# A change to a kernel

A Trainium2 kernel in Tile. Each change is traced through the code before it is run; then its result is given, and at the end why.

## The inputs

From the reference program:

~~~python
D_MODEL = 2048
BATCH = 1
SEQ = 256
DEPTH = 1
DEC_BATCH = 8
DEC_SEQ = 4
PAST_LEN = 2048
PAGE_SIZE = 128
LRU_WIDTH = D_MODEL // 2
LRU_BLOCKS = 8
LRU_BS = LRU_WIDTH // LRU_BLOCKS
LRU_C = 8.0
CONV_W = 4
GLA_HEADS = 4
GLA_DK = D_MODEL // 4 // GLA_HEADS
GLA_DV = D_MODEL // 2 // GLA_HEADS
GLA_RANK = 16
GLA_TAU = 16.0
GLA_CHUNK = 64
MLSTM_HEADS = 4
MLSTM_WIDTH = D_MODEL // 2
MLSTM_DH = MLSTM_WIDTH // MLSTM_HEADS
MLSTM_QKV_BS = 4
MLSTM_NB = MLSTM_WIDTH // MLSTM_QKV_BS
MLSTM_CHUNK = 64
D_FF = 4 * D_MODEL
N_BRANCH = 3
EPS = 1e-6
SPLIT_SIZES = (LRU_WIDTH, GLA_HEADS * GLA_DK, GLA_HEADS * GLA_DK, GLA_HEADS * GLA_DV, GLA_RANK,
               GLA_HEADS * GLA_DV, MLSTM_WIDTH, MLSTM_WIDTH, 2 * MLSTM_HEADS, N_BRANCH * D_MODEL)
D_IN = (LRU_WIDTH + 2 * GLA_HEADS * GLA_DK + 2 * GLA_HEADS * GLA_DV + GLA_RANK
        + 2 * MLSTM_WIDTH + 2 * MLSTM_HEADS + N_BRANCH * D_MODEL)
kernel_name = 'hybrid_rglru_gla_mlstm_decoder_step'
~~~

The reference program's inputs, by name, type and shape:

~~~text
x_prompt: float32 [1, 256, 2048]
x_sample: float32 [8, 4, 2048]
c_prompt: float32 [1, 2048]
c_sample: float32 [8, 2048]
state_lru_h: float32 [1, 8, 1024]
state_lru_conv: float32 [1, 8, 3, 1024]
state_gla: float32 [1, 8, 4, 128, 256]
state_mlstm_C: float32 [1, 8, 4, 256, 256]
state_mlstm_n: float32 [1, 8, 4, 256]
state_mlstm_m: float32 [1, 8, 4]
state_mlstm_conv: float32 [1, 8, 3, 1024]
w_ada: float32 [1, 2048, 12288]
b_ada: float32 [1, 12288]
g_norm1: float32 [1, 2048]
g_norm2: float32 [1, 2048]
w_in: float32 [1, 2048, 12312]
lru_conv_w: float32 [1, 4, 1024]
lru_conv_b: float32 [1, 1024]
lru_w_a: float32 [1, 8, 128, 128]
lru_b_a: float32 [1, 1024]
lru_w_x: float32 [1, 8, 128, 128]
lru_b_x: float32 [1, 1024]
lru_lam: float32 [1, 1024]
gla_w_g2: float32 [1, 16, 512]
gla_b_g: float32 [1, 512]
gla_g_norm: float32 [1, 256]
ml_conv_w: float32 [1, 4, 1024]
ml_conv_b: float32 [1, 1024]
ml_w_q: float32 [1, 256, 4, 4]
ml_w_k: float32 [1, 256, 4, 4]
ml_w_v: float32 [1, 256, 4, 4]
ml_b_if: float32 [1, 8]
ml_g_norm: float32 [1, 256]
w_br_lru: float32 [1, 1024, 2048]
w_br_gla: float32 [1, 1024, 2048]
w_br_ml: float32 [1, 1024, 2048]
w_out: float32 [1, 2048, 2048]
w_ff1: float32 [1, 2048, 8192]
w_ff2: float32 [1, 8192, 2048]
g_final: float32 [2048]
~~~

## The kernel

This version passes the check below. Parts that the changes do not touch are left out, as marked.

~~~python
import math
from contextlib import ExitStack, nullcontext
import concourse.bass as bass
import concourse.tile as tile
from concourse import mybir
from concourse._compat import with_exitstack
F32 = mybir.dt.float32
F32R = mybir.dt.float32r
AF = mybir.ActivationFunctionType
ALU = mybir.AluOpType
AX = mybir.AxisListType
P = 128
D = 2048
KT = D // P
NP = 256
# ... lines 16 to 18 left out
N = NP + NS
EPS = 1e-6
BIG = 3.4028235e38
SH1, SC1, GT1, SH2, SC2, GT2 = range(6)
F16 = mybir.dt.float16
BF16 = mybir.dt.bfloat16
I32 = mybir.dt.int32
CONSTS = [("ident", 128), ("eye", 32), ("bcol", 8), ("smask", 32), ("slo", 32),
          ("glo", 128), ("causal", 128), ("bdm", 128), ("hsel", 4), ("head", 4), ("half", 2)]
PARAMS = [("bada", 96), ("g1", 16), ("g2", 16), ("gf", 16),
          ("lcw", 32), ("lcb", 8), ("mcw", 32), ("mcb", 8), ("ba", 8), ("bx", 8), ("lam", 8), ("bg", 4), ("gn", 2), ("mn", 2),
          ("h0", 64), ("bi", 1), ("bf", 1), ("m0", 8),
          ("wq", 32), ("wk", 32), ("wv", 32), ("wk4", 128)]
def _offsets(spec):
    off, at = {}, 0
    for n, w in spec:
        off[n] = (at, w)
        at += w
    return off, at
COFF, CW = _offsets(CONSTS)
# ... lines 39 to 41 left out
def trunk(ctx, tc, io):
    nc = tc.nc
    PSUM = bass.MemoryType.PSUM
    V, S, G, T, Q = nc.vector, nc.scalar, nc.gpsimd, nc.tensor, nc.sync
    cp = ctx.enter_context(tc.tile_pool(name="cp", bufs=1))
    big = ctx.enter_context(tc.tile_pool(name="big", bufs=1))
    wp = ctx.enter_context(tc.tile_pool(name="wp", bufs=3))
    sp = ctx.enter_context(tc.tile_pool(name="sp", bufs=2))
    pm = ctx.enter_context(tc.tile_pool(name="pm", bufs=4, space=PSUM))
    px = ctx.enter_context(tc.tile_pool(name="px", bufs=2, space=PSUM))
    pi = ctx.enter_context(tc.tile_pool(name="pi", bufs=1, space=PSUM))
    pa = ctx.enter_context(tc.tile_pool(name="pa", bufs=1, space=PSUM))
    ring = ctx.enter_context(tc.tile_pool(name="ring", bufs=1))
    ctx.enter_context(tc.manual_schedule(engines={mybir.EngineType.SP}))
    uid = [0]
    def nm(s):
        uid[0] += 1
        return f"{s}_{uid[0]}"
    def slot(i, dt=F32):
        return big.tile([P, 8, N], dt, tag=f"s{i}", name=nm(f"s{i}"))
    def flat(t):
        return t.rearrange("p a n -> p (a n)")
    def misc():
        return px.tile([P, 512], F32, tag="px", name=nm("px"))
    def longp():
        return pi.tile([P, 512], F32, tag="pi", name=nm("pi"))
    def sc(shape, tag, bufs=2):
        return sp.tile(shape, F32, tag=tag, name=nm(tag), bufs=bufs)
    con = cp.tile([P, CW], F32, tag="con", name="con")
    par = cp.tile([P, PW], F32, tag="par", name="par")
    first = 144
    G.dma_start(par[:, 0:first], io["par"][:, 0:first])
    def C(n):
        a, w = COFF[n]
        return con[:, a:a + w]
    def Pm(n):
        a, w = POFF[n]
        return par[:, a:a + w]
# ... lines 80 to 85 stand in the diff
        return sp.tile([P, N], F32, tag=f"r_{n}", name=nm("row"), bufs=1)
    def t288(dt=F32):
        return sp.tile([P, N], dt, tag="t288", name=nm("t288"), bufs=5)
    def resets(t, val, one, step):
        G.memset(t, one)
        G.memset(t[:, 0:NP:step], val)
        G.memset(t[:, NP:N:TS], val)
        return t
    def head_bcast(p, r, w=N):
        def f(h):
            T.matmul(p[:, 0:w], ident[:, 32 * h:32 * h + 1].to_broadcast([P, P]), r[:, 0:w], start=True, stop=True)
        return f
    at = {"raw": (None,), "hi": (None,), "lo": (None,), "n": 0}
    bufs = {"raw": 3, "hi": 3, "lo": 3}
    def weight_tile(kind):
        i = at[kind][at["n"] % len(at[kind])]
        dt = F32 if kind == "raw" else F32R
        if i is None:
            return wp.tile([P, 1024], dt, tag=kind, name=nm(kind), bufs=bufs[kind])
        if i == "st":
            return sp.tile([P, 1028], dt, tag="st", name=nm("st"), bufs=2)[:, 0:1024]
        return flat(slot(i, dt))[:, 0:1024]
    def weight_tiles():
        at["n"] += 1
        return [weight_tile(n) for n in ("raw", "hi", "lo")]
    def stream(w, blk, act, kt, evac, g0=0, width=512, ahead=True, k0=0, kg=2, behind=None, banks=None):
        nm_t = width // P
        pss = banks or [pm.tile([P, 512], F32, tag="mm", name=nm("mm")) for _ in range(nm_t)]
        for g in range(k0 // kg, kt // kg):
            with tc.high_priority() if ahead else nullcontext():
                raw, hi, lo = (t.rearrange("p (k m) -> p k m", k=kg) for t in weight_tiles())
                Q.dma_start(raw, w[blk, g0 + g].rearrange("p (k m) -> p k m", k=kg))
                pace["hi"] = S.activation(hi, raw, AF.Copy)
                with tc.issue_after(behind.ins) if behind and g == 0 else nullcontext():
                    pace["lo"] = V.tensor_tensor(out=lo, in0=raw, in1=hi.bitcast(F32), op=ALU.subtract)
            def part(m, kk, i):
                k = kg * g + kk
                ps, ms = pss[m][:, :N], slice(m * P, (m + 1) * P)
                xh, xl = act(k)
                w, x = ((hi, xh), (hi, xl), (lo, xh))[i]
                pace["last"] = T.matmul(ps, w[:, kk, ms], x, start=k == k0 and i == 0, stop=k == kt - 1 and i == 2)
            if behind and g == 0:
                for i in range(3):
                    for kk in range(kg):
                        for m in range(nm_t):
                            with tc.issue_after(pace["last"].ins) if pace["last"] else nullcontext():
                                part(m, kk, i)
                yield
                continue
            if behind and g == 1:
                for m in range(nm_t):
                    for kk in range(kg):
                        for i in range(2):
                            with tc.issue_after(pace["last"].ins):
                                part(m, kk, i)
            for m in range(nm_t):
                for kk in range(kg):
                    for i in range(2 if behind and g == 1 else 0, 3):
                        part(m, kk, i)
# ... lines 145 to 150 stand in the diff
        pace.update(every=p.split(), n=-skip)
    def run(gen):
        for _ in gen:
            if pace["every"]:
                if pace["n"] >= 0:
                    step(pace["every"][pace["n"] % len(pace["every"])])
                pace["n"] += 1
            for g in list(side):
                with tc.high_priority(), ExitStack() as behind:
                    for e in ("last", "lo", "hi", "prod"):
                        behind.enter_context(tc.issue_after(pace[e].ins))
                    if next(g, side) is side:
                        side.remove(g)
    side = []
    def beside(g):
        side.append(g)
        return g
    def finish(g):
        while g in side:
            if next(g, side) is side:
                side.remove(g)
    ct, th9 = (t288()[:, 0:KT * 9].rearrange("p (k c) -> p k c", k=KT) for _ in range(2))
    Q.dma_start(ct, io["ct"])
    S.activation(th9, ct, AF.Tanh, scale=0.5)
# ... lines 175 to 178 left out
    def words(a, i, dt):
        return a.bitcast(dt).rearrange("p (a two) -> p a two", two=2)[:, :, i]
    silp = cp.tile([P, KT * 32], BF16, tag="silp", name="silp")
    def silu_parts():
        o = silp.rearrange("p (k c) -> p k c", c=32)
        cols = KT * 9
        r, q = (t288()[:, 0:cols] for _ in range(2))
        G.memset(silp, 0.0)
        c3 = lambda a: a.rearrange("p (k c) -> p k c", k=KT)
        V.tensor_copy(o[:, :, 0:9], c3(words(silc[:, 0:cols], 1, BF16)))
        V.tensor_tensor(out=r, in0=silc[:, 0:cols], in1=words(silc[:, 0:cols], 1, BF16), op=ALU.subtract)
        V.tensor_copy(o[:, :, 9:18], c3(words(r, 1, BF16)))
        V.tensor_tensor(out=q, in0=r, in1=words(r, 1, BF16), op=ALU.subtract)
        V.tensor_copy(o[:, :, 18:27], c3(q))
    mod = cp.tile([P, 6, KT, 9], F32, tag="mod", name="mod")
    modf = mod.rearrange("p j k c -> p (j k c)")
    bada = Pm("bada").rearrange("p (j k) -> p j k", j=6)
    def by_feature(ps, h, n):
        t = t288()[:, 0:n]
        V.transpose(t, ps[:, 256 * h:256 * h + n])
        return t.rearrange("p (m c) -> p m c", c=32)
    slots = {"ids": (None,), "n": 1, "queue": Q}
    halves_of = {}
    def raw_tile():
        i = slots["ids"][slots["n"] % len(slots["ids"])]
        slots["n"] += 1
        if i is None:
            return [ring.tile([P, 2048], F32, tag="ag", name=nm("ag"))]
        if i in ("xh", "xl"):
            if i not in halves_of:
                halves_of[i] = flat(big.tile([P, KT, N], F32, tag=i, name=nm(i)))[:, 0:4096].rearrange("p (i m) -> p i m", i=2), [0, 1]
# ... lines 210 to 212 left out
        if i == "st":
            return [sp.tile([P, 1028], F32, tag="st", name=nm("st"), bufs=2)[:, 0:1024] for _ in range(2)]
        if i == "uh":
            return [sp.tile([P, 2048], F16, tag="uh", name=nm("uh"), bufs=3).bitcast(F32) for _ in range(2)]
        return [flat(slot(i))[:, 0:2048]]
    def cond_product(name, load, each, cols, stat, finish, kt=KT):
        acc_ = []
        def products(raw, q):
            if not acc_:
                acc_.append(pa.tile([P, 512], F32, tag="pa", name=nm("pa")))
            ps = acc_[0]
            for i in range(each):
                k = each * q + i
                n = each // len(raw)
                views = [raw[i // n][:, cols * (i % n):cols * (i % n) + cols]] if n else raw
                w = cols // len(views)
                for h, v in enumerate(views):
                    v = v.rearrange("p (m j f) -> p j m f", j=4, f=32)
                    for j in range(4):
                        pace["prod"] = T.matmul(ps[32 * j:32 * j + 32, h * w // 4:(h + 1) * w // 4], stat(k), v[:, j],
                                                start=k == 0 and h == 0, stop=k == kt - 1, skip_group_check=True)
        def end():
            hs = range(-(-cols // 1024))
            with tc.high_priority():
                pvs = [by_feature(acc_[0], h, min(256, cols // 4 - 256 * h)) for h in hs]
            for h in hs:
                with tc.high_priority():
                    finish(h, pvs[h])
        n = kt // each
        for q in range(n):
            def ld(q=q):
                raw = raw_tile()
                load(raw, q)
                return raw
            yield name, ld, lambda raw, q=q: products(raw, q), end if q == n - 1 else None
    high = {"ids": (None,), "n": 0}
    def high_tile():
        i = high["ids"][high["n"] % len(high["ids"])]
        high["n"] += 1
        if i is None:
            return sp.tile([P, 2048], F16, tag="uh", name=nm("uh"), bufs=3)
        if "xl" not in high:
            high["xl"] = flat(big.tile([P, KT, N], F32, tag="xl", name=nm("xl")))[:, 0:4096].bitcast(F16)
        return high["xl"][:, 2048 * i:2048 * i + 2048]
    def cond_parts(name, load, each, finish):
        acc_ = []
        def parts(u, ks):
            e = [[sc([P, 1], "ue", 12) for _ in range(2)] for _ in u]
            for (w, h, c), (t, scale) in zip(u, e):
                S.activation(h, w, AF.Abs, accum_out=t)
                V.tensor_scalar(t.bitcast(I32), t.bitcast(I32), 0x7F800000, None, ALU.bitwise_and)
                V.tensor_scalar(t, t, 2.0 ** -86, 2.0 ** -14, ALU.max, ALU.mult)
                V.tensor_scalar(scale.bitcast(I32), t.bitcast(I32), -1, 254 << 23, ALU.mult, ALU.add)
                yield
            for (w, h, c), (t, scale), k in zip(u, e, ks):
                S.activation(h, w, AF.Copy, scale=scale)
                S.activation(c, silp[:, 32 * k:32 * k + 32], AF.Copy, scale=t)
                V.scalar_tensor_tensor(words(w, 0, F16), w, scale, h, ALU.mult, ALU.subtract)
                yield
        def products(u, q):
            if not acc_:
                acc_.append(pa.tile([P, 512], F32, tag="pa", name=nm("pa")))
            ps = acc_[0]
            for _ in u[1]:
                pass
            for i, (w, h, c) in enumerate(u[0]):
                a = 0 if each == 2 else 256 * i
                for n, v in enumerate((h, words(w, 0, F16))):
                    v = v.rearrange("p (m j f) -> p j m f", j=4, f=32)
                    for j in range(4):
                        pace["prod"] = T.matmul(ps[32 * j:32 * j + 32, a:a + 256], c, v[:, j], start=q == i == n == 0,
                                                stop=q == KT // each - 1 and n == 1, skip_group_check=True)
        def end():
            for h in range(3 - each):
                with tc.high_priority():
# ... lines 288 to 292 left out
        for q in range(KT // each):
            def ld(q=q):
                raw = raw_tile()
                load(raw, q)
                w = raw if len(raw) == 2 else [raw[0][:, 0:1024], raw[0][:, 1024:2048]]
                h = high_tile()
                u = [(w[i], h[:, 1024 * i:1024 * i + 1024], sp.tile([P, 32], BF16, tag="uc", name=nm("uc"), bufs=6)) for i in range(2)]
                return u, parts(u, [each * q + (i if each == 2 else 0) for i in range(2)])
            yield name, ld, lambda u, q=q: products(u, q), end if q == KT // each - 1 else None
    def ada_finish(kind, n=8):
        def finish(h, pv):
            r = slice(n * h, n * h + n)
            o = mod[:, kind, r, :]
            V.tensor_tensor(out=o, in0=pv[:, :, 0:9], in1=bada[:, kind, r].unsqueeze(2).to_broadcast([P, n, 9]), op=ALU.add)
            if kind in (SC1, SC2):
                gg = Pm("g1" if kind == SC1 else "g2")
                V.scalar_tensor_tensor(o, o, 1.0, gg[:, r].unsqueeze(2).to_broadcast([P, n, 9]), ALU.add, ALU.mult)
        return finish
    wada = {k: io["wada"][i] for i, k in enumerate((GT1, SH2, SC2, GT2))}
    def silu_c(k):
        return silc[:, 9 * k:9 * k + 32]
    def ada(kind):
        def load(raw, k):
            if len(raw) == 2:
                for h in range(2):
                    slots["queue"].dma_start(raw[h], wada[kind][h, k])
            else:
                slots["queue"].dma_start(raw[0].rearrange("p (h m) -> p h m", h=2), wada[kind][:, k].rearrange("h p m -> p h m"))
        return cond_product(kind, load, 1, 2048, silu_c, ada_finish(kind))
    def ada_half(name, kind, h, parts=False):
        def load(raw, q):
            for i, r in enumerate(raw):
                n = 2 // len(raw)
                a = 2 * q + n * i
                slots["queue"].dma_start(r.rearrange("p (k m) -> p k m", k=n), wada[kind][h, a:a + n].rearrange("k p m -> p k m"))
        if parts:
            return cond_parts(name, load, 2, lambda _, pv: ada_finish(kind)(h, pv))
        return cond_product(name, load, 2, 1024, silu_c, lambda _, pv: ada_finish(kind)(h, pv))
    def ada_quarter(kind, h):
        def load(raw, q):
            n = 2048 // len(raw)
            for i, r in enumerate(raw):
                Q.dma_start(r, io["wq"][int(kind == SH1), h, q, :, n * i:n * i + n])
        return cond_product(f"{'sh' if kind == SH1 else 'sc'}{h}", load, 4, 512, silu_c, lambda _, pv: ada_finish(kind, 4)(h, pv))
    def shift_product(name, dst, base, each, step):
        nb = 2 * len(dst)
        def load(raw, q):
            for i in range(each):
                k = each * q + i
                w = io["win"][base:base + nb, k // 2, :, 512 * (k % 2):512 * (k % 2) + 512]
                Q.dma_start(raw[0][:, 512 * nb * i:512 * nb * (i + 1)].rearrange("p (b m) -> p b m", b=nb), w.rearrange("b p m -> p b m"))
        def add(d, o, last):
            while last in side:
# ... lines 346 to 351 left out
        def end(h, pv):
            o = sc([P, 8, 9], "cor")
            V.tensor_copy(o, pv[:, :, 0:9])
            shifts.append(beside(add(dst[h], o, shifts[-1] if shifts else None)))
        return cond_product(name, load, each, 512 * nb, lambda k: modf[:, (SH1 * KT + k) * 9:(SH1 * KT + k) * 9 + 32], end, 4)
    done = set()
    held = []
    shifts = []
    def units():
# ... lines 361 to 368 left out
        for h in range(2):
            yield from ada_half(f"sj{h}", SH2, h, h == 1)
        for h in range(2):
            yield from ada_half(f"sm{h}", SC2, h, h == 1)
        for h in range(2):
            yield from ada_half(f"gt{h}", GT2, h, h == 1)
    left = units()
    also = {}
    def load_one():
        u = next(left, None)
        if u:
            held.append((u[0], u[1](), u[2], u[3]))
# ... lines 381 to 384 left out
    def visit(n=99):
        evaluate()
        for _ in range(min(n, len(held))):
            name, raw, products, end = held.pop(0)
            products(raw)
            if end:
                done.add(name)
                if name == "gt0":
                    late.append(end)
                else:
                    end()
    def step(cs):
        for c in cs:
            if c == "L":
                load_one()
            elif c == "E":
                evaluate()
            elif c == "C":
                with tc.issue_after(pace["hi"].ins), tc.issue_after(pace["lo"].ins):
                    next((0 for u in held if len(u[1]) == 2 and next(u[1][1], 1) is None), 0)
            elif c in "VF":
                with tc.high_priority(), tc.issue_after(pace["last"].ins):
# ... lines 407 to 415 left out
    def sumsq(ps, x, k, s):
        if k == 0:
            S.activation(s, x, AF.Square)
            return
        sq = t288()
        pace["sq"] = S.activation(sq, x, AF.Square)
# ... lines 422 to 424 left out
        elif k == KT - 3:
            pair.append(sq)
        elif k == KT - 2:
            V.tensor_tensor(out=sq, in0=sq, in1=pair.pop(), op=ALU.add)
        if k in (KT - 4, KT - 2, KT - 1):
            pace["sum"] = T.matmul(ps[:, :N], ones, sq, start=k == KT - 4, stop=k == KT - 1)
    pair = []
    def sumsq_last(ps, x, k, s):
        sq = s if k == 0 else t288()
        pace["sq"] = S.activation(sq, x, AF.Square)
        if 0 < k < KT - 4:
            G.tensor_tensor(out=s, in0=s, in1=sq, op=ALU.add)
        else:
            pair.append(sq)
        if k == KT - 1:
            with tc.issue_after(pace["last"].ins):
                for i, q in enumerate(pair):
                    T.matmul(ps[:, :N], ones, q, start=i == 0, stop=i == 4)
    def inv_sqrt(r, src, **ka):
        with tc.high_priority():
# ... lines 445 to 455 left out
    def split(dst_h, dst_l, src):
        n = src.shape[1]
        step = 2 if len(src.shape) == 3 else n
        for a in range(0, n, step):
            r = slice(a, min(a + step, n))
            S.activation(dst_h[:, r], src[:, r], AF.Copy)
            V.tensor_tensor(out=dst_l[:, r], in0=src[:, r], in1=dst_h[:, r].bitcast(F32), op=ALU.subtract)
# ... lines 463 to 468 left out
    xh = big.tile([P, KT, N], F32R, tag="xh", name="xh1")
    xl = big.tile([P, KT, N], F32R, tag="xl", name="xl1")
    ps = longp()
# ... lines 472 to 480 left out
    slots.update(ids=(3, 4, 5, 6, 7, None, "st", "uh"), n=0)
# ... lines 482 to 495 left out
    def samples(x, r, kind, op, V=V):
        xs, h = x[:, :, NP:N], xh[:, r, NP:N]
        V.tensor_tensor(out=smp(x), in0=smp(x), in1=mod[:, kind, r, 1:9].unsqueeze(3).to_broadcast([P, 2, NB, TS]), op=op)
        V.tensor_copy(h, xs)
        return V.tensor_tensor(out=xl[:, r, NP:N], in0=xs, in1=h.bitcast(F32), op=ALU.subtract)
    def scale(k, order=None):
# ... lines 502 to 526 left out
        V.tensor_tensor(out=x[:, :, NP:N], in0=x[:, :, NP:N], in1=rs[:, NP:N].unsqueeze(1).to_broadcast([P, 2, NS]), op=ALU.mult)
# ... lines 528 to 577 left out
    xs_, sums = [], []
    ssq, rs = row("rr"), row("lf")
    also.update(X=more_x, N=norm_part)
# ... lines 581 to 589 left out
    def conv(x, y, w, b, state, cout, scr, tiles=range(8)):
# ... lines 591 to 614 left out
    def lru():
        while not shifts or shifts[0] in side:
            yield
        def log_sigmoid():
            lam = Pm("lam")
# ... lines 620 to 640 left out
            hb = sc([P, 2, 8], "hb", 1)
# ... lines 642 to 651 left out
        hb, ls2, ls4 = res
# ... lines 653 to 661 left out
        ps = {}
# ... lines 663 to 685 left out
        V.tensor_tensor(out=st, in0=aa[:, :, NP:N:TS], in1=Pm("h0").rearrange("p (k b) -> p k b", k=8), op=ALU.mult)
        V.tensor_tensor(out=thi[:, :, NP:N:TS], in0=thi[:, :, NP:N:TS], in1=st, op=ALU.add)
        V.memset(aa[:, :, NP:N:TS], 0.0)
        V.memset(aa[:, :, 0:1], 0.0)
        hh = slot(3)
# ... lines 691 to 707 left out
    also.update(Z=lambda: slots.update(ids=(5, 6, None, 7), n=0))
    beside(finals())
    for q in range(4):
        for i, (b, dst, base) in enumerate(blocks if q < 3 else blocks[4:] + blocks[:4]):
            ev = (add_slot if q else to_slot)(dst, base)
            if q == 1:
                by_rstd(dst, base)
            banks = [misc(), misc()] + [pm.tile([P, 512], F32, tag="mm", name=nm("mm")) for _ in range(2)] if i % 2 else None
# ... lines 716 to 723 left out
    slots.update(queue=G)
# ... lines 725 to 744 left out
    slots.update(ids=(6, 7, "st", None), n=0)
# ... lines 746 to 748 left out
        S.activation(tmp, p, AF.Abs, bias=bias)
# ... lines 750 to 759 left out
        V.tensor_tensor(out=dst, in0=src.unsqueeze(1).to_broadcast([P, 4, NS]), in1=C("head").unsqueeze(2).to_broadcast([P, 4, NS]), op=ALU.mult)
# ... lines 761 to 772 left out
        V.tensor_tensor(out=dst[1], in0=src, in1=dst[0].bitcast(F32), op=ALU.subtract)
# ... lines 774 to 787 left out
        V.tensor_tensor(out=dst, in0=t[0], in1=t[1], op=ALU.add)
# ... lines 789 to 795 left out
        V.tensor_tensor(out=t[:, 1], in0=r, in1=t[:, 0].bitcast(F32), op=ALU.subtract)
# ... lines 797 to 802 left out
        V.tensor_tensor(out=z[:, a], in0=z[:, a], in1=p[:, :N].unsqueeze(1).to_broadcast([P, 2, N]), op=ALU.mult)
# ... lines 804 to 810 left out
    def gla():
# ... lines 812 to 827 left out
        V.tensor_tensor(out=g_cs[:, 0:4], in0=g_cs[:, 0:4], in1=ee[:, 0:4], op=ALU.subtract)
# ... lines 829 to 838 left out
        V.tensor_tensor(out=dp, in0=csp[:, :, :, 63:64].to_broadcast([P, 4, 4, 64]), in1=csp, op=ALU.subtract)
        css, ds_ = smp(cs), smp(d_)
        V.tensor_tensor(out=ds_, in0=css[:, :, :, 3:4].to_broadcast([P, 4, NB, TS]), in1=css, op=ALU.subtract)
# ... lines 842 to 849 left out
        S.activation(d_, d_, AF.Exp, scale=TAU)
        kd = kk_[:, 0:4, :]
        V.tensor_tensor(out=kd, in0=ke, in1=d_, op=ALU.mult)
        yield
        V.tensor_tensor(out=ke, in0=ke, in1=ee[:, 4:8], op=ALU.mult)
# ... lines 855 to 876 left out
        V.tensor_tensor(out=asb, in0=p[:, P:P + NS], in1=C("slo"), op=ALU.max)
# ... lines 878 to 887 left out
                    V.tensor_scalar(kdt[c][:, t, :], pk[t], C("half")[:, c:c + 1], None, ALU.mult)
# ... lines 889 to 947 left out
        tiles, vxs, pos = {}, {}, {}
# ... lines 949 to 991 left out
        at = {}
# ... lines 993 to 1025 left out
    def merge(br, y, w):
        for b in range(4):
# ... lines 1028 to 1050 left out
            def ev(m, p):
                k = 4 * b + m
                a = acc[k // 8][:, k % 8, :]
                if br == 0:
                    V.scalar_tensor_tensor(a, gt[:, m, :], 1.0, p, ALU.add, ALU.mult)
                    return
                t = t288()
                V.scalar_tensor_tensor(t, gt[:, m, :], 1.0, p, ALU.add, ALU.mult)
                (V if br == 1 else G).tensor_tensor(out=a, in0=a, in1=t, op=ALU.add)
                if br == 2:
                    h, l = mrg[k // 8][:, k % 8, :], mrg[2 + k // 8][:, k % 8, :]
                    S.activation(h, a, AF.Copy, scale=0.5)
                    V.scalar_tensor_tensor(l, a, 0.5, h.bitcast(F32), ALU.mult, ALU.subtract)
            run(stream(w, b, lambda k: (y[0][:, k, :], y[1][:, k, :]), 8, ev))
    slots.update(ids=(None, 7), n=0)
# ... lines 1066 to 1082 left out
        S.activation(rt, rt, AF.Exp, scale=-1.0)
        S.activation(rt, rt, AF.Ln, bias=1.0)
        yield
        V.tensor_tensor(out=lf, in0=lf, in1=rt, op=ALU.subtract)
        V.tensor_tensor_scan(gc, one, lf, 0.0, ALU.mult, ALU.add)
        yield
        V.tensor_tensor(out=ar, in0=ar, in1=gc, op=ALU.subtract)
# ... lines 1090 to 1093 left out
        V.tensor_tensor(out=rt[:, NP:N:TS], in0=ar[:, NP:N:TS], in1=m0, op=ALU.max)
# ... lines 1095 to 1097 left out
        V.tensor_tensor(out=gm, in0=gc, in1=mr, op=ALU.add)
# ... lines 1099 to 1104 left out
        S.activation(xr, gm, AF.Exp, scale=-1.0)
# ... lines 1106 to 1109 left out
        V.tensor_tensor(out=bt(rt[:, NP:N]), in0=bt(ar[:, NP:N]), in1=mrs[:, :, 3:4].to_broadcast([P, NB, TS]), op=ALU.subtract)
# ... lines 1111 to 1114 left out
        V.tensor_tensor(out=bt(srow[:, 2, :]), in0=m0.unsqueeze(2).to_broadcast([P, NB, TS]), in1=mrs, op=ALU.subtract)
# ... lines 1116 to 1120 left out
        V.tensor_tensor(out=srow, in0=srow, in1=eye.unsqueeze(1).to_broadcast([P, 3, NS]), op=ALU.mult)
        scol = sc([P, 3], "scol", 1)
        V.tensor_reduce(out=scol, in_=srow, axis=AX.X, op=ALU.add)
        csm = sc([P, 4, NB], "csm", 1)
        V.tensor_tensor(out=csm, in0=csr.unsqueeze(1).to_broadcast([P, 4, NB]), in1=C("hsel").unsqueeze(2).to_broadcast([P, 4, NB]), op=ALU.mult)
# ... lines 1126 to 1136 left out
        gates_.update(mr=mr, xr=xr, scol=scol, csb=csb, col=col)
# ... lines 1138 to 1144 left out
    def mlstm():
# ... lines 1146 to 1159 left out
        V.tensor_tensor(out=w4, in0=Pm("wk4").rearrange("p (n c d) -> p n c d", n=8, c=4),
                        in1=Pm("wq").rearrange("p (n d) -> p n d", n=8).unsqueeze(2).to_broadcast([P, 8, 4, 4]), op=ALU.mult)
        V.tensor_reduce(out=wqk, in_=w4, axis=AX.X, op=ALU.add)
# ... lines 1163 to 1173 left out
        kt = flat(slot(9))[:, 0:2048].rearrange("p (t h e) -> p t h e", t=2, h=4)
        G.memset(vt[:, :, :, 256:257], 1.0)
        for t in range(2):
            for q in range(2):
# ... lines 1178 to 1181 left out
                S.copy(vt[:, t, 2 * q:2 * q + 2, 0:256], p.rearrange("p (h e) -> p h e", h=2))
# ... lines 1183 to 1185 left out
        p = misc()
# ... lines 1187 to 1190 left out
        S.copy(vs[:, 0:256], p[:, 0:256])
        ks = sc([P, 256], "mks", 1)
        p = misc()
# ... lines 1194 to 1197 left out
        S.activation(ks, p[:, 0:256], AF.Copy, scale=scol[:, 1:2])
        yield
        for t in range(2):
            for q in range(2):
                p = misc()
# ... lines 1203 to 1205 left out
                for i in range(2):
                    h = 2 * q + i
                    S.activation(kt[:, t, h, :], p[:, i * 256:i * 256 + 256], AF.Copy, scale=col[:, 2 + t, h:h + 1])
# ... lines 1209 to 1214 left out
        for n in range(8):
            p = misc()
            T.matmul(p[:, :N], bdv[:, n * P:(n + 1) * P], mc[:, n, :], start=True, stop=True)
            S.copy(tf[:, n, :], p[:, :N])
# ... lines 1219 to 1222 left out
        V.tensor_scalar(cis, C("head"), scol[:, 2:3], None, ALU.mult)
        psb = sc([P, NS], "asb", 1)
        V.tensor_scalar(psb, mr[:, NP:N], scol[:, 0:1], 0.0, ALU.subtract, ALU.max)
        S.activation(psb, psb, AF.Exp, scale=-1.0)
        V.tensor_tensor(out=psb, in0=psb, in1=C("smask"), op=ALU.mult)
        p = misc()
# ... lines 1229 to 1231 left out
        pc = misc()
        for j in range(4):
            T.matmul(pc[32 * j:32 * j + 32, NS:NS + 4], eye, cis, start=True, stop=True)
        for h in range(4):
            for e in range(2):
                n = 2 * h + e
                T.matmul(pc[32 * h:32 * h + 32, 0:NS], mc[:, n, NP:N], tf[:, n, NP:N], start=e == 0, stop=e == 1)
        cib = sc([P, 4], "cib", 1)
        V.tensor_copy(cib, pc[:, NS:NS + 4])
        qt = t288()[:, 0:256]
        V.tensor_tensor(out=qt.rearrange("p (h i) -> p h i", h=4), in0=p[:, 0:256].rearrange("p (h i) -> p h i", h=4),
                        in1=cib.unsqueeze(2).to_broadcast([P, 4, 2 * NS]), op=ALU.mult)
        V.transpose(e0[:, 2048:2304], qt)
        V.tensor_tensor(out=psb, in0=psb, in1=pc[:, 0:NS], op=ALU.mult)
# ... lines 1246 to 1250 left out
        for h in range(4):
            p = misc()
            head_bcast(p, mr, NP)(h)
            w0, w1 = (e0[:, 384 * h + a:384 * h + b] for a, b in ((0, 256), (256, 384)))
            for t, w in ((0, w0), (1, w1)):
                V.tensor_scalar(w, p[:, t * P:256], col[:, t, h:h + 1], 0.0, ALU.subtract, ALU.max)
                S.activation(w, w, AF.Exp, scale=-1.0)
                V.tensor_tensor(out=w[:, 0:P], in0=w[:, 0:P], in1=C("causal"), op=ALU.mult)
            p = misc()
# ... lines 1260 to 1268 left out
            if h % 2 == 0:
                cst = sp.tile([P, 1028], F32, tag="st", name=nm("st"), bufs=2)
            for d in range(2):
                p = misc()
                for t in range(2):
                    T.matmul(p[:, 0:257], kt[:, t, h, d * P:(d + 1) * P], vt[:, t, h, :], start=t == 0, stop=t == 1)
                o = ((h % 2) * 2 + d) * 257
                S.copy(cst[:, o:o + 257], p[:, 0:257])
            if h % 2 == 1:
                G.dma_start(io["o_C_p"][h // 2], cst)
            yield
            p = misc()
# ... lines 1281 to 1285 left out
            S.copy(nT[:, 2 * h:2 * h + 2, 0:NP], p.rearrange("p (e i) -> p e i", e=2))
            if h == 3:
                p = misc()
                for t, (a, b) in enumerate(((0, 256), (256, 384))):
                    for i in range(4):
                        T.matmul(p[32 * i:32 * i + 32, P * t:256], ones[:, 0:32], e0[:, 384 * i + a:384 * i + b],
# ... lines 1292 to 1296 left out
        kv = flat(slot(1, F32R))
# ... lines 1298 to 1300 left out
        V.tensor_tensor(out=vn, in0=C("head").unsqueeze(2).to_broadcast([P, 4, NB]), in1=C("bcol").unsqueeze(1).to_broadcast([P, 4, NB]), op=ALU.mult)
        r4 = flat(slot(4, F32R))
# ... lines 1303 to 1305 left out
        s9 = flat(slot(9))
# ... lines 1307 to 1310 left out
        tiles, vxs, pos = {}, {}, {}
# ... lines 1312 to 1314 left out
        def ends():
            p = misc()
# ... lines 1317 to 1319 left out
        def load(n):
            i = n % 4
            tiles[n] = sp.tile([P, 1028], F32, tag="st", name=nm("st"), bufs=2) if i < 2 else s9[:, 1028 * (i - 2):1028 * (i - 1)]
            G.dma_start(tiles[n], io["mC"][n])
        def values(h, half):
            if half == 0:
                vxs[h] = flat(slot((2, 4)[h % 2], F32R))[:, 0:2048].rearrange("p (b e) -> p b e", b=NB)
            spread(vxs[h], vp[:, h], half)
        def inter(n):
# ... lines 1329 to 1338 left out
            if q == 0:
                for j in range(4):
                    c = slice(64 * j, 64 * j + 64 + j // 3)
                    T.matmul(po[32 * j:32 * j + 32, c], psb[:, h], vs[:, c], start=False, stop=False, skip_group_check=True)
            if q == 3:
                pos[h] = sc([P, 257], "os", 1)
                S.copy(pos[h], po[:, 0:257])
        def update(n):
            h, q = n // 4, n % 4
            s4 = tiles[n].rearrange("p (b d e) -> p b d e", b=2, d=2)
            for i in range(2):
                b = 2 * q + i
                pu = misc().rearrange("p (d e) -> p d e", d=2)
                for d in range(2):
                    T.matmul(pu[:, d], kp[:, h, d * P:(d + 1) * P], vxs[h][:, b, :], start=True, stop=True)
                for d in range(2):
                    s = s4[:, i, d, 0:256]
                    V.scalar_tensor_tensor(s, s, csb[:, h, b:b + 1], pu[:, d], ALU.mult, ALU.add)
                s = s4[:, i, :, 256]
                V.scalar_tensor_tensor(s, s, csb[:, h, b:b + 1], pnb[:, h, :, b], ALU.mult, ALU.add)
        def store(n):
            S.dma_start(io["o_C_s"][n], tiles[n])
        def gather(h):
            gather_tokens(nT, h, pos[h])
            p = misc()
            r = slice(32 * h, 32 * h + 32)
# ... lines 1365 to 1371 left out
        at = {}
        def do(s, f, *a):
            at.setdefault(s, []).append(lambda: f(*a))
        def pair(k):
# ... lines 1376 to 1383 left out
        for h in range(4):
            e = pair(2 * h + 1)
            do(e + (3 if h < 3 else 2), gather, h)
            do(e + (4 if h < 3 else 3), head, h)
        for k in range(8):
            s = pair(k)
            do(s, inter, 2 * k)
            do(s, inter, 2 * k + 1)
            for i in range(2):
                n = 2 * k + i
                do(s + i, update, n)
                do(s + i + 1, store, n)
                do(s + i - 3, load, n)
        for h in range(1, 4):
            do(pair(2 * h) - 3, values, h, 0)
            do(pair(2 * h) - 1, values, h, 1)
        def last():
# ... lines 1401 to 1408 left out
        do(e + 3, last)
        do(e + 4, roots)
        yield from steps(at)
# ... lines 1412 to 1415 left out
        for h in range(4):
            a = slice(2 * h, 2 * h + 2)
# ... lines 1418 to 1423 left out
    merge(1, ygla, io["wbg"])
    slots.update(ids=(None,), n=0, queue=Q)
    every("L . . CC CC V" + 12 * " .", skip=10)
    mo = slot(3)
    for b in range(2):
        def ev_mo(m, p, b=b):
            S.activation(mo[:, 4 * b + m, :], p, AF.Tanh, scale=0.5)
        run(stream(win, B_MO + b, act1, KT, ev_mo))
    mos.append(mo)
    visit()
    slots.update(ids=(None, "st", 5), n=0)
    every("L L . L CC CC CC CC CC CC . V . . . L L L CC CC CC CC CC CC V" + 3 * " . . . L L L V", skip=4)
    merge(2, yml, io["wbm"])
    visit()
    slots.update(ids=("xh", "xh", 8, 9, None, "st", 6, 7, "xh", "xh", 8, 9, "xl", "xl", None, "st"), n=0)
    high.update(ids=(None, None, None, 0, 1, 2, 3, None), n=0)
    every("L L . L CC LCC CC LCC CC LCC CC LCC F LCC CC LCC CC LCC CC LCC CC LF . . L L . L L . . ." + 20 * " .")
    x2 = (slot(4), slot(5))
    for i in range(4):
        S.dma_start(x2[i // 2][:, 4 * (i % 2):4 * (i % 2) + 4, :], io["x"][:, 4 * i:4 * i + 4, :])
    pss = longp()
# ... lines 1445 to 1447 left out
    def resid(x, z, kind, k):
        V.scalar_tensor_tensor(x[:, 0:NP], z[:, 0:NP], mod[:, kind, k, 0:1], x[:, 0:NP], ALU.mult, ALU.add)
        t = sc([P, NS], "rs_t", 2)
        bc = [P, NB, TS]
        V.tensor_tensor(out=t.rearrange("p (b t) -> p b t", b=NB), in0=z[:, NP:N].rearrange("p (b t) -> p b t", b=NB),
                        in1=mod[:, kind, k, 1:9].unsqueeze(2).to_broadcast(bc), op=ALU.mult)
        V.tensor_tensor(out=x[:, NP:N], in0=x[:, NP:N], in1=t, op=ALU.add)
    xf = []
    def scaled(b):
        x, f = (t[b // 2][:, 4 * (b % 2):4 * (b % 2) + 4, :] for t in (x2, xf))
        for i in range(4):
            G.tensor_scalar(f[:, i, 0:NP], x[:, i, 0:NP], mod[:, SC2, 4 * b + i, 0:1], None, ALU.mult)
        G.tensor_tensor(out=smp(f), in0=smp(x), in1=mod[:, SC2, 4 * b:4 * b + 4, 1:9].unsqueeze(3).to_broadcast([P, 4, NB, TS]), op=ALU.mult)
    for b in range(4):
        def ev_o(m, p, b=b):
            k = 4 * b + m
            x = x2[k // 8][:, k % 8, :]
            resid(x, p, GT1, k)
            if k == KT - 1:
                with tc.high_priority(), tc.issue_after(pace["last"].ins):
                    visit(4)
                with tc.issue_after(pace["prod"].ins):
                    sumsq(pss, x, k, ssum)
                with tc.high_priority(), tc.issue_after(pace["sum"].ins):
                    visit()
            else:
                sumsq(pss, x, k, ssum)
            if k == KT - 4:
# ... lines 1476 to 1481 stand in the diff
        run(stream(io["wout"], b, act_m, KT, ev_o))
# ... lines 1483 to 1539 stand in the diff
            drain("gt1")
        if hb == 7:
            pss = longp()
            ssum = row("gc")
        ff2(hb, h)
        h = hn
    with tc.issue_after(pace["sq"].ins):
        for k in range(12, 14):
            x = x2[1][:, k - 8, :]
            S.activation(x, x, AF.Copy, scale=Pm("gf")[:, k:k + 1])
    rs = rstd_of(pss)
    for i, (a, b) in enumerate(((0, 1), (1, 3), (3, 6), (6, 8), (8, 11), (11, 14), (14, 16))):
        t = x2[a // 8][:, a % 8:(b - 1) % 8 + 1, :]
        with tc.high_priority():
            if b <= 14:
                V.tensor_tensor(out=t, in0=t, in1=rs.unsqueeze(1).to_broadcast([P, b - a, N]), op=ALU.mult)
            else:
                for k in range(a, b):
                    x = x2[1][:, k - 8, :]
                    V.scalar_tensor_tensor(x, x, Pm("gf")[:, k:k + 1], rs, ALU.mult, ALU.mult)
            (Q, S)[i % 2].dma_start(io["o_y"][:, a:b, :], t)
OUTS = {"o_y": (P, KT, N), "o_lh": (P, 8, 9), "o_lconv": (P, 8, 27), "o_mconv": (P, 8, 27), "o_gla_p": (P, 4, 256),
        "o_gla_s": (8, P, 1024), "o_C_p": (2, P, 1028), "o_C_s": (16, P, 1028), "o_m": (P, 9)}
def _consts():
    import numpy as np
# ... lines 1565 to 1580 left out
    c["half"] = p[:, None] // 64 == np.arange(2)[None]
    return np.concatenate([np.asarray(c[n], dtype=f) for n, _ in CONSTS], 1)
def kernel(**inputs):
# ... lines 1584 to 1586 left out
    I = {k: np.asarray(v) for k, v in inputs.items()}
    def pack(w, width=512):
        k, m = w.shape
        n = 1024 // width
        return np.ascontiguousarray(w.reshape(k // (n * P), n, P, m // width, width).transpose(3, 0, 2, 1, 4)).reshape(
            m // width, k // (n * P), P, 1024)
# ... lines 1593 to 1595 left out
    def flat(v):
        return v.reshape(v.shape[0], -1)
    wi = I["w_in"][0]
    win = np.concatenate([wi[:, 0:3072], wi[:, 3088:6160], wi[:, 6168:]], 1)
    wsm = np.concatenate([wi[:, 6160:6168].reshape(D, 2, 4).transpose(0, 2, 1).reshape(D, 8), wi[:, 3072:3088], np.zeros((D, 8), np.float32)], 1)
    c = np.concatenate([I["c_prompt"], I["c_sample"]], 0)
    def rows(v):
        return np.repeat(np.moveaxis(v, -1, 0), 32, 0).reshape(P, -1)
    bif = I["ml_b_if"][0]
    p = {
        "lcw": fm(I["lru_conv_w"][0]), "lcb": fm(I["lru_conv_b"][0]), "mcw": fm(I["ml_conv_w"][0]), "mcb": fm(I["ml_conv_b"][0]),
        "ba": fm(I["lru_b_a"][0]), "bx": fm(I["lru_b_x"][0]), "lam": fm(I["lru_lam"][0]),
        "g1": fm(I["g_norm1"][0]), "g2": fm(I["g_norm2"][0]), "gf": fm(I["g_final"]), "bg": fm(I["gla_b_g"][0]),
        "gn": fm(I["gla_g_norm"][0]), "mn": fm(I["ml_g_norm"][0]), "bada": fm(I["b_ada"][0]),
        "h0": fm(I["state_lru_h"][0]),
        "bi": rows(bif[0:4]), "bf": rows(bif[4:8]), "m0": rows(I["state_mlstm_m"][0]),
    }
    for n in "qkv":
        p["w" + n] = I["ml_w_" + n][0].reshape(8, P, 4).transpose(1, 0, 2)
    p["wk4"] = np.repeat(I["ml_w_k"][0].reshape(-1, 16), 4, 0).reshape(8, P, 16).transpose(1, 0, 2)
    par = np.concatenate([flat(p[n]) for n, _ in PARAMS], 1)
    x = np.concatenate([I["x_prompt"].reshape(NP, D), I["x_sample"].reshape(NS, D)], 0)
    mC = np.concatenate([I["state_mlstm_C"][0], I["state_mlstm_n"][0][..., None]], -1)
    arrays = {
        "lst": np.ascontiguousarray(flat(fm(I["state_lru_conv"][0]))), "mst": np.ascontiguousarray(flat(fm(I["state_mlstm_conv"][0]))),
        "wg2": np.tile(np.pad(I["gla_w_g2"][0], ((8, 8), (0, 0))), (4, 1)),
        "x": np.ascontiguousarray(fm(x)), "ct": np.ascontiguousarray(fm(c)), "par": np.ascontiguousarray(par), "con": _consts(),
        "wada": np.ascontiguousarray(I["w_ada"][0].reshape(KT, P, 6, 2, 1024)[:, :, [GT1, SH2, SC2, GT2]].transpose(2, 3, 0, 1, 4)),
        "wq": np.ascontiguousarray(I["w_ada"][0].reshape(4, 4, P, 6, 4, 512)[:, :, :, [SC1, SH1]].transpose(3, 4, 0, 2, 1, 5)).reshape(2, 4, 4, P, 2048),
# ... lines 1625 to 1631 stand in the diff
    nc = _bacc.Bacc("TRN2", target_bir_lowering=False, num_devices=1, dynamic_dma_scratch_size=2048)
    io = {}
    for n, a in arrays.items():
        io[n] = nc.dram_tensor(n, a.shape, F32, kind="ExternalInput").ap()
    for n, s in OUTS.items():
        io[n] = nc.dram_tensor(n, s, F32, kind="ExternalOutput").ap()
    with tile.TileContext(nc, schedule_with_timeline_sim=True) as tc:
        trunk(tc, io)
    r = _run(nc, [arrays], core_ids=[0]).results[0]
    y = r["o_y"].transpose(2, 1, 0).reshape(N, D)
    lh = r["o_lh"].transpose(2, 1, 0).reshape(9, 1024)
    def convs(o):
        o = o.transpose(2, 1, 0).reshape(27, 1024)
        return o[0:3].reshape(1, 1, 3, 1024), o[3:].reshape(1, NB, 3, 1024)
    plc, slc = convs(r["o_lconv"])
    pmc, smc = convs(r["o_mconv"])
    gp = r["o_gla_p"].transpose(1, 0, 2).reshape(1, 1, 4, P, 256)
    gs = r["o_gla_s"].reshape(4, 2, P, 4, 256).transpose(1, 3, 0, 2, 4).reshape(1, NB, 4, P, 256)
    cp = r["o_C_p"].reshape(2, P, 2, 2, 257).transpose(0, 2, 3, 1, 4).reshape(1, 1, 4, 256, 257)
    cs = r["o_C_s"].reshape(4, 4, P, 2, 2, 257).transpose(1, 3, 0, 4, 2, 5).reshape(1, NB, 4, 256, 257)
    m = r["o_m"][::32].transpose(1, 0)
    c_ = np.ascontiguousarray
    return (c_(y[:NP].reshape(1, NP, D)), c_(y[NP:].reshape(NB, TS, D)),
            c_(lh[0:1].reshape(1, 1, 1024)), c_(plc), c_(gp), c_(cp[..., :256]), c_(cp[..., 256]), c_(m[0:1].reshape(1, 1, 4)), c_(pmc),
            c_(lh[1:].reshape(1, NB, 1024)), c_(slc), c_(gs), c_(cs[..., :256]), c_(cs[..., 256]), c_(m[1:].reshape(1, NB, 4)), c_(smc))
~~~

## The check

Each version is built for the chip and then run in the instruction-level simulator with its race detector on. The run must end, and the outputs must be finite and agree with the reference within bounds. A version can fail by a data race, a semaphore race, a deadlock, NaN or inf, wrong values, a read of memory that it has not written, or a refusal by the build. The simulator fills memory that was never written with NaN and refuses most reads of bytes that still belong to an earlier tile. Tile gives a tile its slot at its first write; tiles of one tag take their slots in the order in which the code first writes them, while other ready work may be reordered; a deadlock over slots is found when the kernel is built.

## Change 1, to the kernel above

~~~diff
--- before.py
+++ after.py
@@ -80,6 +80,7 @@
     ident, eye = C("ident"), C("eye")
     ones = cp.tile([P, P], F32, tag="ones", name="ones")
     V.memset(ones, 1.0)
+    junk = con[:, 0:512].bitcast(BF16)
     eps = cp.tile([P, 1], F32, tag="eps", name="eps")
     V.memset(eps, EPS)
     def row(n):
@@ -145,6 +146,67 @@
                 if g == kt // kg - 1:
                     with tc.high_priority():
                         evac(m, pss[m][:, :N])
+            yield
+    def power_of_two(p, n):
+        q, t, u = (sc([P, 1], f"lam{half['c'] % 2 * 3 + i}", 1) for i in range(3))
+        half["c"] += 1
+        V.tensor_reduce(out=q, in_=p[:, 0:n], axis=AX.X, op=ALU.add)
+        V.tensor_scalar(q.bitcast(I32), q.bitcast(I32), 0x7F000000, 1, ALU.bitwise_and, ALU.logical_shift_right)
+        V.tensor_scalar(u.bitcast(I32), q.bitcast(I32), -1, 204 << 23, ALU.mult, ALU.add)
+        V.tensor_scalar(t.bitcast(I32), q.bitcast(I32), 50 << 23, None, ALU.add)
+        return t, u
+    half = {"raw": [], "pair": [], "r": 0, "p": 0, "n": 0, "c": 0}
+    parted = {}
+    def half_raw():
+        i = half["raw"][half["r"] % len(half["raw"])]
+        half["r"] += 1
+        if i in ("raw", "lo"):
+            return wp.tile([P, 1024], F32, tag=i, name=nm(i), bufs=3)
+        tag, n, of = i
+        if n == 0:
+            parted[tag] = flat(big.tile([P, of // 4, N], F32, tag=tag, name=nm(tag)))
+        return parted[tag][:, 1024 * n:1024 * n + 1024]
+    def half_pair():
+        i = half["pair"][half["p"] % len(half["pair"])]
+        half["p"] += 1
+        t = wp.tile([P, 2048], F16, tag=i, name=nm(i), bufs=3)
+        return t[:, 0:1024], t[:, 1024:2048]
+    def stream_half(w, blk, act, kt, evac, back, g0=0, width=512):
+        nm_t, kg = width // P, 1024 // width
+        n = kt // kg
+        pss = [pm.tile([P, 512], F32, tag="mm", name=nm("mm")) for _ in range(nm_t)]
+        raws, sums = [], sc([P, 4], "sums", 2)
+        with tc.high_priority():
+            for g in range(n):
+                raw = half_raw()
+                Q.dma_start(raw, w[blk, g0 + g])
+                pace["hi"] = S.activation(junk, raw, AF.Square, accum_out=sums[:, g:g + 1])
+                raws.append(raw)
+            p = misc()
+            T.matmul(p[:, 0:n], words(ones, 1, BF16), words(sums[:, 0:n], 1, BF16), start=True, stop=True)
+            t, u = power_of_two(p, n)
+            c = sc([P, 1], "pc", 3)
+            V.tensor_tensor(out=c, in0=t, in1=back, op=ALU.mult)
+        for g in range(n):
+            with tc.high_priority():
+                hi, lo = half_pair()
+                half["n"] += 1
+                if half["n"] % 2:
+                    pace["hi"] = S.activation(hi, raws[g], AF.Copy, scale=u)
+                else:
+                    V.tensor_scalar(hi, raws[g], u, None, ALU.mult)
+                pace["lo"] = V.scalar_tensor_tensor(lo, raws[g], u, hi, ALU.mult, ALU.subtract)
+                hi, lo = (t_.rearrange("p (k m) -> p k m", k=kg) for t_ in (hi, lo))
+            for m in range(nm_t):
+                for kk in range(kg):
+                    k = kg * g + kk
+                    ps, ms = pss[m][:, :N], slice(m * P, (m + 1) * P)
+                    xh, xl = act(k)
+                    for i, (a, x) in enumerate(((hi, xh), (hi, xl), (lo, xh))):
+                        pace["last"] = T.matmul(ps, a[:, kk, ms], x, start=k == 0 and i == 0, stop=k == kt - 1 and i == 2)
+                if g == n - 1:
+                    with tc.high_priority():
+                        evac(m, pss[m][:, :N], c)
             yield
     pace = {"every": (), "n": 0, "last": None}
     def every(p, skip=0):
@@ -1476,6 +1538,14 @@
                 S.activation(sc([P, 1], "warm", 1), ssum[:, 0:1], AF.Sqrt)
         if b == 3:
             drain("sm1")
+            q2 = sc([P, 2], "q2", 1)
+            for i, (kind, f) in enumerate(((SC2, 64.0), (SH2, 2.0))):
+                S.activation(junk[:, 0:9 * KT], modf[:, 9 * KT * kind:9 * KT * (kind + 1)], AF.Square, scale=f, accum_out=q2[:, i:i + 1])
+            p = misc()
+            T.matmul(p[:, 0:2], ones, q2, start=True, stop=True)
+            xback, u = power_of_two(p, 2)
+            r = modf[:, 9 * KT * SH2:9 * KT * (SC2 + 1)]
+            V.tensor_scalar(r, r, u, None, ALU.mult)
             xf.extend((slot(6), slot(7)))
             for i in range(3):
                 scaled(i)
@@ -1483,57 +1553,73 @@
     every("")
     scaled(3)
     rs = rstd_of(pss)
-    xh2 = big.tile([P, KT, N], F32R, tag="xh", name="xh2")
-    xl2 = big.tile([P, KT, N], F32R, tag="xl", name="xl2")
+    x16 = big.tile([P, 2, KT, N], F16, tag="xh", name="x16")
     with tc.high_priority():
         for k in range(KT):
             f = row(("ar", "mr")[k % 2])
             E = V if k < 2 else G
-            h, l, sh = xh2[:, k, :], xl2[:, k, :], mod[:, SH2, k, 0:1]
+            h, l, sh = x16[:, 0, k, :], x16[:, 1, k, :], mod[:, SH2, k, 0:1]
             V.tensor_tensor(out=f, in0=xf[k // 8][:, k % 8, :], in1=rs, op=ALU.mult)
             S.activation(h[:, 0:NP], f[:, 0:NP], AF.Identity, bias=sh)
             fs = f[:, NP:N].rearrange("p (b t) -> p b t", b=NB)
             E.tensor_tensor(out=fs, in0=fs, in1=mod[:, SH2, k, 1:9].unsqueeze(2).to_broadcast([P, NB, TS]), op=ALU.add)
             S.activation(h[:, NP:N], f[:, NP:N], AF.Copy)
-            V.scalar_tensor_tensor(l[:, 0:NP], f[:, 0:NP], sh, h[:, 0:NP].bitcast(F32), ALU.add, ALU.subtract)
-            E.tensor_tensor(out=l[:, NP:N], in0=f[:, NP:N], in1=h[:, NP:N].bitcast(F32), op=ALU.subtract)
+            V.scalar_tensor_tensor(l[:, 0:NP], f[:, 0:NP], sh, h[:, 0:NP], ALU.add, ALU.subtract)
+            E.tensor_tensor(out=l[:, NP:N], in0=f[:, NP:N], in1=h[:, NP:N], op=ALU.subtract)
     facc = (slot(6), slot(7))
     pss = None
+    half["raw"] = ["raw", "raw", "raw"] + [("xl", i, 64) for i in range(4)] + [("s8", i, 32) for i in range(2)] + [("s3", i, 32) for i in range(2)]
+    half["pair"] = ["hi", "lo"]
     def ff1(hb):
-        hh, hl = slot(hb % 2, F32R), slot(2 + hb % 2, F32R)
-        for b in range(2):
-            def ev(m, p, b=b):
+        h = slot(2)
+        rows = sc([P, 8], "lam6", 1)
+        for b in range(4):
+            def ev(m, p, c, b=b):
+                i = 2 * b + m
                 r = t288()
-                S.activation(r, p, AF.Relu)
-                G.tensor_tensor(out=r, in0=r, in1=r, op=ALU.mult)
-                i = 4 * b + m
-                split(hh[:, i, :], hl[:, i, :], r)
-            run(stream(io["wf1"], 2 * hb + b, ahead=hb + b > 0, act=lambda k: (xh2[:, k, :], xl2[:, k, :]), kt=KT, evac=ev))
-        return hh, hl
+                S.activation(r, p, AF.Relu, scale=c)
+                S.activation(h[:, i, :], r, AF.Square, accum_out=rows[:, i:i + 1])
+            run(stream_half(io["wf1"], 4 * hb + b, lambda k: (x16[:, 0, k, :], x16[:, 1, k, :]), KT, ev, xback, width=256))
+        with tc.high_priority():
+            q = sc([P, 1], "hq", 1)
+            S.activation(rows, rows, AF.Square, accum_out=q)
+            p = misc()
+            T.matmul(p[:, 0:1], ones, q, start=True, stop=True)
+            back, u = power_of_two(p, 1)
+            hx = big.tile([P, 2, 8, N], F16, tag=f"s{hb % 2}", name=nm("hx"))
+            for i in range(0, 8, 2):
+                r = slice(i, i + 2)
+                S.activation(hx[:, 0, r], h[:, r], AF.Copy, scale=u)
+                V.scalar_tensor_tensor(hx[:, 1, r], h[:, r], u, hx[:, 0, r], ALU.mult, ALU.subtract)
+        return hx, back
     def ff2(hb, h):
+        hx, back = h
         for b in range(4):
-            def ev(m, p, b=b):
+            last = []
+            def ev(m, p, c, b=b):
                 k = 4 * b + m
                 a = facc[k // 8][:, k % 8, :]
                 if hb == 0:
-                    S.copy(a, p)
+                    S.activation(a, p, AF.Copy, scale=c)
                     return
                 x = x2[k // 8][:, k % 8, :]
                 if hb < 7:
-                    V.tensor_tensor(out=a, in0=a, in1=p, op=ALU.add)
+                    V.scalar_tensor_tensor(a, p, c, a, ALU.mult, ALU.add)
                     if hb == 6:
                         resid(x, a, GT2, k)
                     return
+                if m == 0:
+                    g = mod[:, GT2, 4 * b:4 * b + 4, :]
+                    V.tensor_scalar(g, g, c, None, ALU.mult)
                 resid(x, p, GT2, k)
                 sumsq_last(pss, x, k, ssum)
                 if k < KT - 4:
                     S.activation(x, x, AF.Copy, scale=Pm("gf")[:, k:k + 1])
-            run(stream(io["wf2"], b, lambda k: (h[0][:, k, :], h[1][:, k, :]), 8, ev, g0=4 * hb))
+            run(stream_half(io["wf2"], b, lambda k: (hx[:, 0, k, :], hx[:, 1, k, :]), 8, ev, back, g0=4 * hb))
     h = ff1(0)
-    at.update(raw=(None, None, 8))
     slots.update(ids=(9, None, "st"), n=0)
     high.update(ids=(None,))
-    every("E L . L . L . . C C C C C C C C C C C C V . .")
+    every("E L . . L . . L . . C . C . C . C . C . C . C . C . C . C . C . C . . V . . .")
     for hb in range(8):
         hn = ff1(hb + 1) if hb < 7 else None
         if hb == 6:
@@ -1625,7 +1711,7 @@
         "win": pack(win), "wsm": np.ascontiguousarray(wsm.reshape(KT, P, 32).transpose(1, 0, 2)).reshape(P, 512),
         "lruw": np.ascontiguousarray(np.concatenate([I["lru_w_a"][0], I["lru_w_x"][0]], 0).transpose(1, 0, 2)).reshape(P, 2048),
         "wbl": pack(I["w_br_lru"][0]), "wbg": pack(I["w_br_gla"][0]), "wbm": pack(I["w_br_ml"][0]),
-        "wout": pack(I["w_out"][0]), "wf1": pack(I["w_ff1"][0]), "wf2": pack(I["w_ff2"][0]),
+        "wout": pack(I["w_out"][0]), "wf1": pack(I["w_ff1"][0], 256), "wf2": pack(I["w_ff2"][0]),
         "gla": np.ascontiguousarray(I["state_gla"][0].reshape(2, 4, 4, P, 256).transpose(2, 0, 3, 1, 4)).reshape(8, P, 1024),
         "mC": np.ascontiguousarray(mC.reshape(4, 2, 4, 2, P, 257).transpose(2, 0, 4, 1, 3, 5)).reshape(16, P, 1028),
     }
~~~

### Trace

1. The diff, hunk by hunk.
   - `junk` aliases `con[:, 0:512]` as 1024 BF16 columns.
   - `power_of_two` adds [P,1] tiles under tags `lam0`..`lam5`, bufs 1, chosen by `half["c"]`.
   - `half_raw`/`half_pair` reuse tags raw, lo, hi, xl, s8, s3.
   - `stream_half` uses four (or two) `mm` banks, a `px` bank, and tags `sums` (2) and `pc` (3).
   - The b == 3 block adds `q2`, `xback`, and an in-place scaling of SH2/SC2 in `mod`.
   - xh2/xl2 become `x16` (F16, tag xh).
   - `ff1`/`ff2` use `h` in s2, `rows` in `lam6`, `hx` in s0/s1, and `back`.
   - The `every` pattern changes.
   - `wf1` is packed at width 256.

2. `junk`: which constants does it overwrite? Widths 128+32+8+32+32+128+128 = 488, so ident through causal go, plus 24 columns of bdm. The first write is in `ev_o` at b == 3. The printed uses of ident, eye, causal and slo lie in gla/mlstm, before wout. `by_feature` uses `V.transpose`, not ident. The body of `rstd_of` is left out. Tile orders earlier readers of `con` before the overwrite, so no printed line is harmed.

3. Weight shapes. `pack(w, 256)`: n = 4, giving (32, 4, P, 1024) for wf1. `ff1` indexes `4*hb+b`, at most 31, with g 0..3; kg = 4, n = 4. For wf2, width 512 gives kg = 2, kt = 8, n = 4, g0 = 4*hb up to 28, so the last group is 31 of 32. Both fit.

4. Sizes. `x16` is 2*16*288*2 = 18432 bytes, the same as the F32R xh tile. `hx` is 2*8*288*2 = 9216, equal to a slot. A pair is 2048*2 = 4096, the same as 1024 F32. ("xl", i, 64) makes [P,16,N], 4608 columns, and 4*1024 fits; ("s8", i, 32) makes 2304 columns, and 2*1024 fits. No growth there.

5. Arithmetic of `power_of_two`. With exponent field E of the sum, the mask and shift give (E//2)<<23; t has field E//2+50 and u has 204-E//2. These add to 254, so t*u = 1. The integers are small multiples of 2^23 below 2^31, exact even through an fp32 ALU, which the Trainium skill gives as VectorE's compute type. Scaled weights stay below about 2^14.5, inside fp16's range. `words(ones, 1, BF16)` is the upper half of 1.0, which is 1.0; the truncated sums lose under one percent, which that margin covers.

6. Operand legality. fp16 by fp16 matmuls write fp32 PSUM banks; `V.tensor_reduce` and `V.scalar_tensor_tensor` take at most one PSUM tensor. GpSimd's added operands (`E.tensor_tensor` on f, h, l) are all SBUF. These places raise nothing.

7. Tags of `power_of_two`: how long does a returned `t` live against one slot per tag? The line is `q, t, u = (sc([P, 1], f"lam{half['c'] % 2 * 3 + i}", 1) for i in range(3))`. So q/t/u are lam0/lam1/lam2 on even counts and lam3/lam4/lam5 on odd counts, each with bufs 1. `half["c"]` starts at 0 and rises by 1 per call.

8. Run the calls.
   - Call 0 is `xback, u = power_of_two(p, 2)`: xback is lam1, u is lam2.
   - Call 1 is `ff1(0)`, b = 0: q, t, u are lam3, lam4, lam5, then `V.tensor_tensor(out=c, in0=t, in1=back, op=ALU.mult)` with back = xback reads lam1.
   - Call 2 is `ff1(0)`, b = 1: q, t, u are lam0, lam1, lam2. Its `V.tensor_scalar(t.bitcast(I32), q.bitcast(I32), 50 << 23, ...)` is the first write of a new lam1 tile, which needs xback's only slot.

9. Is xback free by then? Its release depends on all its accessors. `run(stream_half(io["wf1"], 4 * hb + b, ..., ev, xback, width=256))` passes it to every wf1 stream, hb 0..7 and b 0..3. In the b = 1 stream itself the read `in1=back` comes after the new `t` is written and takes that `t` as `in0`. The new t therefore waits for xback's release; the release waits for this multiply; the multiply waits for the new t. That is a closed cycle, independent of engine timing and priorities. No copy of xback into another tile stands between: `xback` is the tile `t` itself.

10. Could another count parity escape? `half["c"]` is changed only inside `power_of_two`, whose printed calls are the b == 3 block, `stream_half` and `ff1`. Any parity at call 0 meets its own tag again two calls later, and 32 wf1 streams follow. Earlier uses of the lam tags in `log_sigmoid` lie in lines left out; the bufs asked for here is 1 in the printed call.

11. The same fault in `ff2`: `back, u = power_of_two(p, 1)` in `ff1` is held through four `stream_half` calls of `ff2`, with the next `ff1`'s calls before them. It meets its own tag as well. So the second holder has the same cycle, later in the code.

12. Remaining places. `c` under `pc` with 3 buffers is read only by its own stream's evac, and streams follow each other in order. `rows` in `lam6` is finished before the next `ff1` writes it. `sums` has 2 buffers and each stream's reader is the matmul straight after. `junk` is written again by each Square on the same engine, and nothing reads it. None of these changes the finding.

13. Weighing. The shapes, value ranges and operand rules hold on the printed lines. The single-slot lam tags holding xback and back form a certain cycle at the second wf1 stream, which the build's slot assignment should meet before anything executes. The forecast is a deadlock over slots.

Verdict before the run: it deadlocks (chance of passing: 4 in 100).

### Result

The version deadlocked.

~~~text
DeadlockException: Deadlock detected!
Tile lam1_1807_12953 (needed by I-12958, InstTensorScalarPtr from kernel.py::156) is waiting for a slot of tag 'lam1' of pool 'sp' (bufs=1); all of that tag's slots are held by lam1_1714_12296.
Tile lam0_1839_13229 (needed by I-13232, InstTensorReduce from kernel.py::153) is waiting for a slot of tag 'lam0' of pool 'sp' (bufs=1); all of that tag's slots are held by lam0_1806_12952.
Tile raw_1882_13530 (needed by I-13531, InstDMACopy from kernel.py::182) is waiting for a slot of tag 'raw' of pool 'wp' (bufs=3); all of that tag's slots are held by raw_1835_13216, raw_1836_13219, raw_1881_13527.
If the tiles on a line above must be live at the same time, raise bufs= for their tag or give some of them another tag.
  line 1724, in kernel: with tile.TileContext(nc, schedule_with_timeline_sim=True) as tc:
~~~

## Trying a fix

Steps 8 and 9 found it: `lam1_1714_12296` is `xback`, and `lam1_1807_12953` is the new `t` that line 156 writes. The `lam0` and `raw` waits queue behind it. Step 11's `back` needs the same cure: long-lived factors must leave the `lam` tags.

~~~diff
--- before.py
+++ after.py
@@ -1544,5 +1544,7 @@
             p = misc()
             T.matmul(p[:, 0:2], ones, q2, start=True, stop=True)
-            xback, u = power_of_two(p, 2)
+            xt, u = power_of_two(p, 2)
+            xback = q2[:, 0:1]
+            V.tensor_copy(xback, xt)
             r = modf[:, 9 * KT * SH2:9 * KT * (SC2 + 1)]
             V.tensor_scalar(r, r, u, None, ALU.mult)
@@ -1582,9 +1584,11 @@
             run(stream_half(io["wf1"], 4 * hb + b, lambda k: (x16[:, 0, k, :], x16[:, 1, k, :]), KT, ev, xback, width=256))
         with tc.high_priority():
-            q = sc([P, 1], "hq", 1)
+            q = sc([P, 1], "hq", 2)
             S.activation(rows, rows, AF.Square, accum_out=q)
             p = misc()
             T.matmul(p[:, 0:1], ones, q, start=True, stop=True)
-            back, u = power_of_two(p, 1)
+            ht, u = power_of_two(p, 1)
+            back = q
+            V.tensor_copy(back, ht)
             hx = big.tile([P, 2, 8, N], F16, tag=f"s{hb % 2}", name=nm("hx"))
             for i in range(0, 8, 2):
~~~

`xback` moves into `q2`, whose sums the matmul has already read, and no later tile takes that tag. `back` moves into `hq`; two buffers hold one block's factor while the next `ff1` makes another. Every remaining `lam` tile is then last read before its tag's next write. Space grows by one [P,1] tile. The risk is a fault hidden behind the deadlock, in the `s3`, `s8` and `xl` weight tiles or in the fp16 ranges, since nothing has executed yet. Chance of passing: 77 in 100.

The patched version passed the check.

The pass confirms that moving `xback` and `back` out of the `lam` tags removes the deadlock, and that the fp16 path meets the bounds; neither move was tested alone, and the patched version was not run on a chip. The patch cures the fault for the check and gives up no part of the change. It costs a `V.tensor_copy` per factor and a second `hq` slot. No further printed place needs mending.

## Why change 1 failed

A tile's slot frees only after all accessors of the tile, which is the release rule of the tile framework, and tiles of one tag are first written in code order. So a result may stay in a single-slot tag only if its last read does not depend on the next tile of that tag. Before the change no printed line called `power_of_two`, so nothing held a `lam` slot this way.

On a chip. The build stops while the instructions are being ordered, so no program exists and nothing reaches a chip.

The trace in hindsight. Steps 7 to 9 decided it and hold: they name the tag, the holder and the second wf1 stream. The call parities recount correctly: call 0 even, call 1 odd, call 2 even.

Step 11's `back` is a second holder, by a longer route. The first one is the `t` of call 5, in `lam4`. Call 7, in the next `ff1`, writes that tag but does not read this `back`. The reads come in `ff2`, where each multiply also takes a `t` from a still later call, and the odd ones of those calls need the same tags after call 7. Because the build stopped at `xback`, no run showed this cycle by itself.

Step 2 places two lines wrongly. The first write of `junk` is not in `ev_o` but in the loop body under `if b == 3:`, before the last `wout` stream is run. One use of `eye`, in the product for `srow`, stands outside `gla` and `mlstm`, though still above the `wout` loop. Neither slip changes the finding. Step 2 also rested on left-out lines for `rstd_of`. The patched version keeps `junk` as it is and passes, so the aliasing does no harm under the check. Step 10 left earlier users of the `lam` tags open; the slot was held by `xback`, so they play no part in this deadlock.

To carry over. When a helper hands back tiles from rotating single-slot tags, count how many later calls fall inside the longest life of a returned tile, and check whether the last read of the old tile depends on a call that reuses its tag, directly or through later calls.
